# A change to a kernel

A Trainium2 kernel in raw Bass. Each change is traced through the code before it is run; then its result is given, and at the end why.

## The inputs

From the reference program:

~~~python
D_MODEL = 1024
BATCH = 1
SEQ = 128
DEPTH = 2
DEC_BATCH = 1
DEC_SEQ = 256
PAST_LEN = 128
GRID_W = 64
D_MIX = D_MODEL
ATTN_WIDTH = D_MIX // 2
POOL_WIDTH = D_MIX - ATTN_WIDTH
HEAD_DIM = 64
N_HEADS = ATTN_WIDTH // HEAD_DIM
N_KV_HEADS = 2
KV_WIDTH = N_KV_HEADS * HEAD_DIM
POOL_WINDOWS = (2, 4, 8, 16)
N_POOL_GROUPS = len(POOL_WINDOWS)
POOL_GC = POOL_WIDTH // N_POOL_GROUPS
IN_COLS = ATTN_WIDTH + 2 * KV_WIDTH + POOL_WIDTH
D_FF = 2816
N_EXPERTS = 8
TOP_K = 2
D_FF_EXPERT = 2816
N_DENSE = (DEPTH + 1) // 2
N_MOE = DEPTH // 2
Q_BLOCK = 128
ROPE_THETA = 10000.0
EPS = 1e-6
kernel_name = "hybrid_pool_gqa_prefix_diffusion_step"
_drawn_inputs = setup_inputs
def setup_inputs(seed: int = 0) -> dict:
    key = jax.random.key(seed)
    ks = jax.random.split(key, 32)
    f32 = jnp.float32
    def nrm(k, shape, scale=1.0):
        return jax.random.normal(k, shape, f32) * scale
    D = D_MODEL
    return {
        "x_prompt": nrm(ks[0], (BATCH, SEQ, D)),
        "x_sample": nrm(ks[1], (DEC_BATCH, DEC_SEQ, D)),
        "cache_k": nrm(ks[2], (DEC_BATCH, DEPTH, PAST_LEN, N_KV_HEADS, HEAD_DIM)),
        "cache_v": nrm(ks[3], (DEC_BATCH, DEPTH, PAST_LEN, N_KV_HEADS, HEAD_DIM)),
        "c": nrm(ks[4], (DEC_BATCH, D)),
        "c_ctx": nrm(ks[5], (D,)),
        "norm1_w": 1.0 + nrm(ks[6], (DEPTH, D), 0.05),
        "norm2_w": 1.0 + nrm(ks[7], (DEPTH, D), 0.05),
        "ada_w": nrm(ks[8], (DEPTH, D, 6 * D), 0.5 * D ** -0.5),
        "ada_b": nrm(ks[9], (DEPTH, 6 * D), 0.02),
        "w_in": nrm(ks[10], (DEPTH, D, IN_COLS), D ** -0.5),
        "w_o": nrm(ks[11], (DEPTH, D_MIX, D), D_MIX ** -0.5),
        "q_norm_w": 1.0 + nrm(ks[12], (DEPTH, HEAD_DIM), 0.05),
        "k_norm_w": 1.0 + nrm(ks[13], (DEPTH, HEAD_DIM), 0.05),
        "pool_w": nrm(ks[14], (DEPTH, N_POOL_GROUPS, POOL_GC, POOL_GC), POOL_GC ** -0.5),
        "pool_scale": 1.0 + nrm(ks[15], (DEPTH, POOL_WIDTH), 0.1),
        "ffn_w1": nrm(ks[16], (N_DENSE, D, D_FF), D ** -0.5),
        "ffn_w3": nrm(ks[17], (N_DENSE, D, D_FF), D ** -0.5),
        "ffn_w2": nrm(ks[18], (N_DENSE, D_FF, D), D_FF ** -0.5),
        "router_w": nrm(ks[19], (N_MOE, D, N_EXPERTS), D ** -0.5),
        "router_b": nrm(ks[20], (N_MOE, N_EXPERTS), 0.01),
        "moe_w1": nrm(ks[21], (N_MOE, N_EXPERTS, D, D_FF_EXPERT), D ** -0.5),
        "moe_w3": nrm(ks[22], (N_MOE, N_EXPERTS, D, D_FF_EXPERT), D ** -0.5),
        "moe_w2": nrm(ks[23], (N_MOE, N_EXPERTS, D_FF_EXPERT, D), D_FF_EXPERT ** -0.5),
    }
def setup_inputs(seed=0):
    import zlib
    import numpy as np
    out = dict(_drawn_inputs(seed))
    spreads = {}
    factors = {'cache_k': 3.165, 'cache_v': 3.021, 'q_norm_w': 8.0, 'router_b': 22.444}
    for name, (base, spread) in spreads.items():
        noise = np.random.default_rng([zlib.crc32(name.encode()), seed]).standard_normal(out[name].shape)
        drawn = base * np.exp(spread * noise) if base else spread * noise
        out[name] = __import__('jax').numpy.asarray(drawn.astype(out[name].dtype))
    for name, factor in factors.items():
        out[name] = (out[name] * factor).astype(out[name].dtype)
    return out
~~~

## The kernel

This version passes the check below. Parts that the changes do not touch are left out, as marked.

~~~python
import concourse.bass as bass
from concourse import mybir
from contextlib import ExitStack
import numpy as np
P = 128
D = 1024
KD = D // P
DEPTH = 2
N_PROMPT, N_SAMPLE, PAST = 128, 256, 128
N = N_PROMPT + N_SAMPLE
NT = N // P
HD = 64
N_HEADS, N_KV = 8, 2
ATTN = N_HEADS * HD
KV_W = N_KV * HD
POOL_W = D - ATTN
WINDOWS = (2, 4, 8, 16)
NG = len(WINDOWS)
IN_COLS = ATTN + 2 * KV_W + POOL_W
FF = 2816
NF = FF // P
NE = 8
GRID_W = 64
THETA = 10000.0
EPS = 1e-6
SLOTS = 6
SPLIT = 3
UCOLS = 256
UNIT = KD * UCOLS
MODS = 6 * KD
ADA_UNITS = 6 * D // UCOLS
ADA_FIRST = 2 * KD * P // UCOLS
MIX_UNITS = 6 + D // UCOLS
GROUPS = NF // 2
X_WITH = 3
WIDE, EXTRA = 1, P // 4
CAP = N + EXTRA
MORE = 5
PASSES = NE + MORE
def ff_order(first, n):
    out = [(first, 0), (first, 1)]
    for g in range(first, first + n):
        if g + 1 < first + n:
            out += [(g + 1, 0), (g + 1, 1)]
        out.append((g, 2))
    return out
def load_order():
    out = []
    out += [("ada", 0, u) for u in range(ADA_FIRST)]
    for l in range(DEPTH):
        late = [("ada", l, u) for u in range(ADA_FIRST, ADA_UNITS)]
        mix = [("mix", l, u) for u in range(MIX_UNITS)]
        out += mix[:3]
        for i in range(3):
            out += [late[i], mix[3 + i]]
        out += late[3:4] + mix[6:7] + late[4:6] + mix[7:8] + late[6:8] + mix[8:9] + late[8:] + mix[9:]
        if l == 0:
            ff = [("ff", g, k) for g, k in ff_order(0, GROUPS)]
            first = [("ada", 1, u) for u in range(ADA_FIRST)]
            out += ff[:2] + first[:5] + [("ff", 0, 2)] + first[5:] + [u for u in ff[2:] if u != ("ff", 0, 2)]
    out += [("moe", g, k) for g, k in ff_order(0, NE * GROUPS)]
    for p in range(NE, PASSES):
        out += [("moe", g, k) for g, k in ff_order(p * GROUPS, GROUPS)]
    return out
def split_order():
    out = [("mix", 0, u) for u in range(MIX_UNITS)]
    out += [("ff", g, k) for g in range(GROUPS) for k in range(3)]
    out += [("mix", 1, u) for u in range(MIX_UNITS)]
# ... lines 69 to 77 stand in the diff
NQK = NQ + N_KV
NCHUNK = NQK + 1 + NG
def head_chunk(j):
    return NQ + j if j < N_KV else j - N_KV
UNIT_CHUNKS = (2, 4, 6, 7, 9, 11)
def chunk_unit(j):
    u = next(i for i, n in enumerate(UNIT_CHUNKS) if j < n)
    return u, (j - (UNIT_CHUNKS[u - 1] if u else 0)) * P
PAD = max(WINDOWS) // 2
X_BANKS = ((3, 4, 5, 6, 7), (1, 2, 6, 7), (3, 4, 5, 6, 7), (1, 2, 6, 7))
HALF = D // 2
OUT_BANKS = ((3, 4, 5), (2, 6, 7))
DENSE_BANKS = ((6, 4, 2), (7, 5, 3))
HALVES_FIRST = [(t, h) for h in range(2) for t in range(NT)]
TILES_FIRST = [(t, h) for t in range(NT) for h in range(2)]
X_ORDER = (TILES_FIRST, HALVES_FIRST, TILES_FIRST, HALVES_FIRST)
PADW = PAD + N_PROMPT + PAD + N_SAMPLE + PAD
SEQS = ((0, N_PROMPT), (N_PROMPT, N))
PADDED = (PAD, 2 * PAD + N_PROMPT)
STEPS = [(t, j) for t in range(NT) for j in range(NQ)]
NS = len(STEPS)
SCORE_BANKS = ((0, 1), (2, 6))
TURN_BANKS, PV_BANK, POOL_BANK = (3, 4), 5, 4
OUT_HALF = UNIT // 2
OUT_HALVES = 6
ADA_STEPS = ADA_FIRST + NQ
OUT_PARTS = 4 * NT
OUT_FREES = (2 * NT, 3 * NT, 4 * NT)
C_ID, C_ONE, C_BLK, C_PERM, C_TRI = 0, P, 2 * P, 3 * P, 4 * P
C_IOTA = 5 * P
C_RANK = C_IOTA + N
C_SEL = C_RANK + NE
C_TIE = C_SEL + 2
C_ROW = C_TIE + NE
C_LIM = C_ROW + 2 * NE
C_EPS = C_LIM + 2 * NE
N_CONST = C_EPS + 1
M_COS, M_SIN, M_INV = 0, N_SAMPLE, 2 * N_SAMPLE
N_MTAB = M_INV + NG * N
def constants():
    c = np.zeros((P, N_CONST), np.float32)
    i = np.arange(P)
    c[:, C_ID:C_ID + P] = np.eye(P)
    c[:, C_ONE:C_ONE + P] = 1.0
    c[:, C_BLK:C_BLK + P] = (i[:, None] // HD == i[None, :] // HD)
    nf = HD // 4
    half = (i // nf) % 2
    partner = np.where(half == 0, i + nf, i - nf)
    c[partner, C_PERM + i] = np.where(half == 0, -1.0, 1.0)
    c[:, C_TRI:C_TRI + P] = (i[:, None] < i[None, :])
    c[:, C_IOTA:C_IOTA + N] = np.arange(N)[None, :]
    c[:, C_RANK:C_RANK + NE] = (NE - np.arange(NE))[None, :]
    for j in range(4):
        c[32 * j, C_SEL] = c[32 * j + 1, C_SEL + 1] = 1.0
    e = np.arange(NE)
    c[:, C_TIE:C_TIE + NE] = np.where(e == 0, NE * 2 * N, NE - 1 - e)[None, :]
    c[:, C_EPS] = D * EPS
    lim = P + EXTRA * (e == WIDE)
    c[:, C_LIM:C_LIM + 2 * NE] = np.concatenate([lim, lim + P])[None, :]
    c[:, C_ROW:C_ROW + 2 * NE] = np.concatenate([e * CAP + lim, e * CAP + lim + P])[None, :]
    m = np.zeros((P, N_MTAB), np.float32)
    inv = (np.float32(THETA) ** (-np.arange(nf, dtype=np.float32) / np.float32(nf))).astype(np.float32)
    t = np.arange(N_SAMPLE)
    pos = np.stack([(t // GRID_W), (t % GRID_W)]).astype(np.float32)
    ang = pos[(i % HD) // (2 * nf)] * inv[i % nf][:, None]
    m[:, M_COS:M_COS + N_SAMPLE] = np.cos(ang)
    m[:, M_SIN:M_SIN + N_SAMPLE] = np.sin(ang)
    for g, w in enumerate(WINDOWS):
# ... lines 146 to 151 left out
def build(nc, x_prompt, x_sample, cache_k, cache_v, c, c_ctx, norm1_w, norm2_w, ada_w, ada_b,
# ... lines 153 to 163 left out
    with ctx:
# ... lines 165 to 169 left out
        w_hi = sb("w_hi", [P, SPLIT, UNIT], f32r)
        w_lo = sb("w_lo", [P, SPLIT, UNIT], f32r)
# ... lines 172 to 194 left out
        xs = nc.dram_tensor("tokens_by_expert", [NE * CAP, D], f32, kind="Internal").ap()
        gm = nc.dram_tensor("gate_rows", [DEPTH, 2, 2 * KD, P], f32, kind="Internal").ap()
# ... lines 197 to 211 left out
        qn = part(arena, 0, NQK, N)
        raw = part(arena, 2304, N_KV, N)
        sq = part(arena, 3456, 3, N)
        hr = part(arena, 4608, N_KV, N)
        v_new = part(arena, 5376, NT, KV_W)
        vT = part(arena, 5760, N)
        diff = part(arena, 6144, NG, N)
        upad = part(arena, 7680, NG, PADW)
        win = part(arena, 9312, 2, PADW)
        rope_a = part(arena, 10128, 2, N_SAMPLE)
        rope_b = part(arena, 10640, 2, N_SAMPLE)
        k_nat = part(arena, 11152, N_KV, P)
        kc_nat = part(arena, 11408, DEPTH, N_KV * P)
        vc = part(arena, 11920, DEPTH, KV_W)
        kcT = part(arena, 12176, N_KV, PAST)
        probs = part(arena, 2304, 2, 2, N)
        probsT = part(arena, 3840, 2, N)
        g_nat = part(arena, 6144, UCOLS)
        silu_h = part(arena, 6400, UCOLS)
        zeros = part(arena, 10128, D)
        h_nat = part(arena, 7040, NT, D)
        onehot = part(arena, 6144, NT, P)
        g_tok = part(arena, 6528, UCOLS)
        silu_tok = part(arena, 6784, UCOLS)
        xg = part(arena, 7040, 2, D)
        y_tok = part(arena, 9088, 2, D)
        lgT = part(arena, 11136, N)
        over = part(arena, 11520, 3, MORE, 2 * NE)
        flags = part(arena, 11760, 8, 2 * NE)
        ranks = part(arena, 12016, 5, NE)
        pairs = part(arena, 12056, 2, NE, NE)
        low, high = slice(0, P // 2), slice(P // 2, P)
        quarters = [slice(i * EXTRA, (i + 1) * EXTRA) for i in range(4)]
        y_x = part(arena, 3072, D // 4)
        silu_x = part(arena, 3584, P)
        g_x = part(arena, 3840, P)
        x_x = part(arena, 4096, KD, EXTRA)
        gx = part(arena, 4096 + KD * EXTRA, 2, EXTRA)
        y_in = [part(arena, 3072, NT, D), part(arena, 7040, NT, D)]
        gate_row = part(tables, 0, 2, D)
        mtab = part(tables, 0, N_MTAB)
        pw = part(tables, N_MTAB, DEPTH * NG, P)
        bank = [ctx.enter_context(nc.psum_tensor(f"bank{i}", [P, 512], f32)) for i in range(8)]
        ident = const[:, C_ID:C_ID + P]
        ones = const[:, C_ONE:C_ONE + P]
        blocks = const[:, C_BLK:C_BLK + P]
        halves = blocks[:, 0:P:HD]
        perm = const[:, C_PERM:C_PERM + P]
        tri = const[:, C_TRI:C_TRI + P]
        iota = const[:, C_IOTA:C_IOTA + N]
        rank = const[:, C_RANK:C_RANK + NE]
        eps = const[:, C_EPS:C_EPS + 1]
        cond_sel = const[:, C_SEL:C_SEL + 2]
        tie = const[:, C_TIE:C_TIE + NE]
        R_CTX, R_C, R_PS, R_QN, R_KN, R_END = 0, KD, 2 * KD, 2 * KD + DEPTH * NG, 2 * KD + DEPTH * NG + 2, 2 * KD + DEPTH * NG + 4
        def adab(l):
            return cols[:, 0, l * MODS:(l + 1) * MODS]
        def normw(n):
            a = DEPTH * MODS + (n % 2) * DEPTH * KD + (n // 2) * KD
            return cols[:, 0, a:a + KD]
        slot_full = [sem(f"slot_full{s}") for s in range(SLOTS)]
        def slot(u):
            return ring[:, RING_AT[u] % SLOTS, :]
        def block(u):
            return slot(u).rearrange("p (k n) -> p k n", k=KD)
        def full(u):
            return slot_full[RING_AT[u] % SLOTS]
# ... lines 279 to 294 stand in the diff
                    return t(u).rearrange("p (c r n) -> p c r n", r=2, n=HD)
                if u[0] == "mix" and u[2] == 3:
                    return t(u).rearrange("p (k n) -> p k n", k=KD)[:, :, 0:KV_W]
                return t(u)
            return view
        def raw_of(u):
            if u[0] == "mix" and u[2] == 0:
                return slot(u)[:, 0:KD * KV_W].rearrange("p (c n) -> p c n", n=HD).unsqueeze(2).to_broadcast(
                    (P, KD * N_KV, 2, HD))
            return whole(slot)(u)
        def mixed(t, j, tile):
            if tile == 0 and j < 2:
                return (g_hi, g_lo)[t][:, j, :]
            return (a_hi, a_lo)[t][:, j, tile * P:(tile + 1) * P]
        ADA_SUMS = UCOLS - 4 * ADA_FIRST
        s_x, s_const, s_mtab, s_rows, s_pw, s_cache, s_router = map(
            sem, ("x_in", "const_in", "mtab_in", "rows_in", "pw_in", "cache_in", "router_in"))
        s_xna, s_xnv, s_xnT = sem("x_normed_act"), sem("x_normed_dve"), sem("x_normed_turned")
        s_colsT, s_cols, s_cond = sem("cols_transposed"), sem("cols_kept"), sem("cond_silu")
        s_pad = sem("pads_zeroed")
        s_dve, s_pool = sem("dve_step"), sem("pool_step")
        per = lambda name, n=DEPTH: [sem(f"{name}{i}") for i in range(n)]
        s_ada, s_mod, s_apk, s_apm = per("ada_done"), per("mod_ready"), per("ada_kept"), per("ada_summed")
        s_c0 = sem("cond_zeroed")
        s_hi, s_lo = per("weights_hi", SPLIT), per("weights_lo", SPLIT)
        s_naf, s_nhi = per("norm_affine", 2), sem("norm_hi")
        s_ym, s_res, s_nsq, s_nvar, s_nstd, s_nrs, s_nh = map(sem, (
            "y_gated", "x_added", "norm_squares", "norm_var", "norm_std", "norm_rstd", "norm_out"))
        s_proj = per("proj_done")
        s_sq, s_var, s_kqn, s_qw, s_qk = map(sem, ("squares", "head_var", "k_normed", "q_weighted", "qk_ready"))
        s_qss, s_qvar, s_qstd = map(sem, ("q_sums", "q_var", "q_std"))
        s_raw, s_ss, s_std, s_rot, s_ra = map(sem, ("raw_kept", "head_sum", "head_std", "rotated", "rope_cos"))
        s_u, s_v, s_kt, s_kn = map(sem, ("u_kept", "v_kept", "k_transposed", "k_nat_kept"))
        s_kct, s_kck, s_vT, s_vn = map(sem, ("cache_transposed", "cache_kept", "vT_kept", "v_transposed"))
        s_d, s_pool_mm, s_pooled, s_pool_hi = map(sem, ("pool_diff", "pool_product", "pooled", "pooled_hi"))
        s_sc, s_mx, s_ex, s_pn, s_pt, s_ptk, s_pv, s_av, s_ah = map(sem, (
            "scores", "score_max", "probs_exp", "probs_normed", "probs_transposed", "probsT_kept",
            "pv_done", "attn_kept", "attn_hi"))
        s_wo = sem("wo_done")
        s_oh_h = sem("output_hi_half")
        s_out, s_kv = sem("stores"), per("kv_stores")
        S = {n: sem(f"ff_{n}") for n in ("first", "up", "silu", "mul", "tr", "g_hi", "g_lo", "down")}
        def item(g, s):
            return g * NT + s + 1
        s_hnt, s_hnk = sem("h_nat_transposed"), sem("h_nat_kept")
        s_lgT, s_lgk, s_lg, s_dl, s_ed, s_sel, s_posd = map(sem, (
            "logitsT", "logitsT_kept", "logits", "top2_gap", "top2_exp", "selected", "positions"))
        s_cnt = sem("expert_counts")
        s_oh, s_gd, s_dest, s_info = map(sem, ("onehot_ready", "gathered", "destinations", "passes_listed"))
        s_z, s_zero, s_xs = sem("zeros_ready"), sem("tokens_zeroed"), sem("tokens_scattered")
        s_xg = per("tokens_loaded", 2)
        s_xgt, s_ah2, s_al2 = sem("tokens_transposed"), sem("tokens_hi"), sem("tokens_lo")
        s_gTt, s_gT, s_gm, s_gr = map(sem, ("gates_turned", "gatesT_kept", "gate_rows_stored", "gate_rows_loaded"))
        s_first, s_up, s_silu, s_mul, s_gt, s_gh, s_gl, s_down = map(sem, (
            "moe_up_half", "moe_up", "moe_silu", "moe_mul", "moe_g_transposed", "moe_g_hi", "moe_g_lo", "moe_down"))
        s_ya, s_yv, s_ys = sem("y_kept_act"), sem("y_kept_dve"), per("y_stored", 2)
        s_order = sem("experts_ranked")
        s_xk, s_xup, s_xsilu, s_xmul, s_xgT, s_xgk, s_xdown, s_xy, s_xys = map(sem, (
            "extra_tokens_kept", "extra_up", "extra_silu", "extra_mul", "extra_g_transposed", "extra_g_kept",
            "extra_down", "extra_y_kept", "extra_y_stored"))
        s_end = sem("passes_done")
        s_yin, s_c2, s_comb = per("y_back", NT), sem("second_scaled"), sem("combined")
        N_ROW_LOADS, N_CACHE_LOADS = 10, 3 * DEPTH
        def turned(p, i):
            return 2 * (p - 1) + i + 1 + (p > WIDE)
        X_TURNED = turned(WIDE, 1) + 1
        def x_count(n, t, h):
# ... lines 362 to 364 left out
        def loaded(p):
            return 16 * ((p + 1) // 2 + (p > WIDE and (p - WIDE) % 2))
        def token_bank(p):
            return bank[4 if p == WIDE + 1 else 3]
# ... lines 369 to 383 left out
        def _(sp):
            def free(u):
# ... lines 386 to 392 left out
                if before[0] == "moe" and before[1] // GROUPS == WIDE:
# ... lines 394 to 398 left out
            def ff_unit(u, g, w1, w3, w2):
                free(u)
                kind = u[2]
                if kind < 2:
                    dst = slot(u).rearrange("p (k m n) -> p k m n", k=KD // 2, m=2)
                    r = kind * (D // 2)
                    for m, w in enumerate((w1, w3)):
# ... lines 406 to 411 left out
            def mix(l, u):
# ... lines 413 to 417 left out
                elif u < 3:
                    columns(m, w_in[l], (u - 1) * UCOLS)
                elif u == 3:
                    columns(m, w_in[l], ATTN + KV_W, KV_W)
                elif u < 6:
# ... lines 423 to 431 left out
            def tokens(p, row):
                sp.wait_ge(s_xs, 16 * 2 * NT)
                sp.wait_ge(s_gd, 2)
                if p == WIDE + 1:
                    sp.wait_ge(s_xgt, X_TURNED)
                elif p >= 3:
# ... lines 438 to 440 left out
            for u in RING[:RING_AT[("moe", 0, 0)]]:
# ... lines 442 to 447 left out
                elif u[0] == "mix":
# ... lines 449 to 459 left out
            for u in RING[RING_AT[("moe", 0, 0)]:RING_AT[("moe", NE * GROUPS, 0)]]:
# ... lines 461 to 467 left out
                if g == G_LOAD and u[2] == 2 and p + 1 < NE:
                    tokens(p + 1, xs[(p + 1) * CAP:(p + 1) * CAP + P, :])
                    if p + 1 == WIDE:
                        at = WIDE * CAP + P
                        sp.dma_start(xg[quarters[0], 1 - WIDE % 2, :], xs[at:at + EXTRA, :]
                                     ).then_inc(s_xg[1 - WIDE % 2], 16)
            sp.wait_ge(s_info, 1)
            def more(p):
# ... lines 476 to 480 left out
                for u in RING[RING_AT[("moe", p * GROUPS, 0)]:RING_AT[("moe", p * GROUPS, 0)] + 3 * GROUPS]:
# ... lines 482 to 500 left out
        def _(pe):
# ... lines 502 to 637 left out
            def values(l, s):
# ... lines 639 to 644 left out
                for kt, v in enumerate(vs):
# ... lines 646 to 681 left out
            def output(l):
# ... lines 683 to 685 left out
                for h in range(2):
                    for kh in range(2):
# ... lines 688 to 691 left out
                        elif h == 1 and kh == 0:
                            pe.wait_ge(s_gT, l + 1)
                        wh, wl = (t(u).rearrange("p (k n) -> p k n", k=KD // 2) for t in (hi_of, lo_of))
                        for t in range(NT):
# ... lines 696 to 699 left out
                            last.then_inc(s_wo, 1)
# ... lines 701 to 703 left out
                            elif h == 0 and kh == 0 and t == 1:
# ... lines 705 to 792 left out
            def turn_extra():
                pe.wait_ge(s_xg[1 - WIDE % 2], 16)
                for k in range(KD):
                    last = tr(bank[3][:, k * EXTRA:(k + 1) * EXTRA], xg[quarters[0], 1 - WIDE % 2, k * P:(k + 1) * P],
                              ident[quarters[0], quarters[0]])
                last.then_inc(s_xgt, 1)
            def up(G):
                p, g = divmod(G, GROUPS)
                tile = slice(p % 2 * P, p % 2 * P + P)
                for k in range(KD):
                    u = ("moe", G, k // 4)
# ... lines 804 to 809 left out
                    if k == 3:
                        last.then_inc(s_first, 1)
                last.then_inc(s_up, 1)
            def up_extra(g):
                G = WIDE * GROUPS + g
# ... lines 815 to 818 left out
                for k in range(KD):
                    w = slot(("moe", G, k // 4)).rearrange("p (k n) -> p k n", k=KD // 2)[:, k % 4, :]
                    for i, rows_ in enumerate(quarters):
# ... lines 822 to 827 left out
            def down_extra(g):
                w = slot(("moe", WIDE * GROUPS + g, 2)).rearrange("p (f n) -> p f n", f=2)
                pe.wait_ge(s_xgk, g + 1)
                if g == 0:
                    pe.wait_ge(s_yv, WIDE)
                for f in range(2):
                    for i, rows_ in enumerate(quarters):
# ... lines 835 to 837 left out
            def down(G):
                p, g = divmod(G, GROUPS)
                u = ("moe", G, 2)
                wait_split(u)
                pe.wait_ge(s_gl, G + 1)
                if g == 0 and p >= 2:
                    pe.wait_ge(s_ya, p - 1)
                    pe.wait_ge(s_yv, p - 1)
                    if p == WIDE + 1:
# ... lines 847 to 855 left out
                last.then_inc(s_down, 1)
            def passes(groups):
                for G in groups:
                    p, g = divmod(G, GROUPS)
                    up(G)
                    if p == WIDE:
                        up_extra(g)
                    if G > groups[0]:
                        down(G - 1)
                        if (G - 1) // GROUPS == WIDE:
# ... lines 866 to 870 left out
                    if p == WIDE:
                        turn_extra_g(g)
                    if g in G_TOK and p + 1 < NE:
                        i = g - G_TOK[0]
                        if i == 0 and p == WIDE:
                            pe.wait_ge(s_ya, WIDE)
# ... lines 877 to 879 left out
                    if G == WIDE * GROUPS - 1:
                        pe.wait_ge(s_al2, 2 * WIDE + 2)
# ... lines 882 to 915 left out
        def _(act):
# ... lines 917 to 938 left out
            def hi(u, freed):
                wait_unit(act, u)
                if freed:
                    act.wait_ge(*freed)
                A(whole(hi_of)(u), raw_of(u), ACT.Copy).then_inc(hi_count(u)[0], 1)
            def mix_hi(l, u):
                def used(l, v):
                    if v < 0:
                        return (S["first"], GROUPS) if v == -3 else ((S["up"], S["down"])[v + 2], NT * GROUPS)
                    return (s_proj[l], UNIT_CHUNKS[v]) if v < 6 else (s_wo, l * OUT_PARTS + (v - 5) * NT)
                hi(("mix", l, u), used(l, u - 3) if u >= 3 or l == 1 else None)
# ... lines 950 to 970 left out
            def norm_out(n):
                sh = 0 if n % 2 == 0 else 3 * KD
                act.wait_ge(s_mod[n // 2], n % 2 + 1)
                for k in range(KD + 1):
                    if k < KD and k % 2 == 0:
                        act.wait_ge(s_xnT, n * KD + k + 1)
                        for q, (a, b) in enumerate(SEQS):
# ... lines 978 to 1039 left out
                        n = N_PROMPT if t == 0 else N
                        ada_keep(l, ADA_STEPS + s, bank[7])
                        act.wait_ge(s_mx, l * NS + s + 1)
                        for i in range(2):
                            h = t * N_HEADS + 2 * j + i
                            last = A(probs[:, s % 2, i, 0:n], bank[SCORE_BANKS[s % 2][i]][:, 0:n], ACT.Exp,
                                     bias=att[:, s % 2, 2 + i:3 + i], scale=rq[:, 3, h:h + 1],
                                     accum_out=att[:, s % 2, 4 + i:5 + i])
                        last.then_inc(s_ex, 1)
                    if s >= 2:
                        t, j = STEPS[s - 2]
                        act.wait_ge(s_pv, l * NS + s - 1)
                        A(mixed(0, j, t), bank[PV_BANK][:, 0:P], ACT.Copy).then_inc(s_ah, 1)
                    if s < OUT_HALVES:
                        out_hi(l, *divmod(s, 2))
                    if s < NG:
                        keep_pooled(l, s)
                    if 1 <= s <= NS:
                        act.wait_ge(s_pt, l * NS + s)
                        if STEPS[s - 1][0] == 0:
                            last = A(probsT[:, :, 0:P], bank[TURN_BANKS[0]][:, 0:2 * P].rearrange(
                                "p (i n) -> p i n", i=2), ACT.Copy)
                        else:
                            for i in range(2):
                                last = A(probsT[:, i, :], bank[TURN_BANKS[i]][:, 0:N], ACT.Copy)
                        last.then_inc(s_ptk, 1)
                    if s == 2:
                        store_kv(l)
            def pooling(l):
                for g in range(NG):
                    act.wait_ge(s_pool_mm, l * NG + g + 1)
                    A(a_hi[:, NQ + g, :], bank[g % 2][:, 0:N], ACT.Copy,
                      scale=cols[:, 1, R_PS + l * NG + g:R_PS + l * NG + g + 1]).then_inc(s_pool_hi, 1)
            def dense_hi(g, kind):
                if g == 0:
                    freed = (s_wo, OUT_FREES[kind])
                elif kind == 0:
                    freed = (S["first"], g)
                else:
                    freed = ((S["up"], S["down"])[kind - 1], item(g - 1, NT - 1))
                hi(("ff", g, kind), freed)
            def dense():
                load_table(ACT.Silu)
                for g in range(GROUPS):
                    for s in range(NT):
                        if s == NT - 1:
                            if g + 1 < GROUPS:
                                dense_hi(g + 1, 0)
                            else:
                                mix_hi(1, 0)
                                squares(2, 0, 0)
                                squares(2, 0, 1)
                        act.wait_ge(S["up"], item(g, s))
                        A(silu_h, bank[0][:, 0:UCOLS], ACT.Silu).then_inc(S["silu"], 1)
                        if s == NT - 1 and g + 1 < GROUPS:
                            dense_hi(g + 1, 1)
                        if s == 0:
                            dense_hi(g, 2)
                        act.wait_ge(S["tr"], item(g, s))
                        A(g_hi[:], bank[1][:, 0:UCOLS].rearrange("p (f n) -> p f n", f=2), ACT.Copy
                          ).then_inc(S["g_hi"], 1)
                load_table(ACT.Sqrt)
                for t in range(1, NT + 1):
                    if t < NT:
                        squares(2, t, 0)
                        squares(2, t, 1)
# ... lines 1106 to 1112 stand in the diff
                A(a_hi[:, 4 * i:4 * i + 4, tile], src[:, :].rearrange("p (k n) -> p k n", k=4), ACT.Copy
                  ).then_inc(s_ah2, 1)
            def keep_y(p):
                act.wait_ge(s_down, (p + 1) * GROUPS)
                if p >= 2:
                    act.wait_ge(s_ys[p % 2], 16 * (p // 2))
                A(y_tok[:, p % 2, 0:512], bank[4 + p % 2 * 2][:, :], ACT.Copy).then_inc(s_ya, 1)
                if p == WIDE:
                    act.wait_ge(s_xdown, GROUPS)
                    A(y_x, bank[5][:, 0:D // 4], ACT.Copy).then_inc(s_xy, 1)
            def store_y(p):
                act.wait_ge(s_ya, p + 1)
                act.wait_ge(s_yv, p + 1)
                if p == 0:
                    act.wait_ge(s_xs, 16 * 2 * NT)
                act.dma_start(xs[p * CAP:p * CAP + P, :], y_tok[:, p % 2, :]).then_inc(s_ys[p % 2], 16)
                if p == WIDE:
                    act.wait_ge(s_xy, 1)
                    for i, rows_ in enumerate(quarters):
                        act.dma_start(xs[p * CAP + P:p * CAP + P + EXTRA, i * D // 4:(i + 1) * D // 4], y_x[rows_, :]
                                      ).then_inc(s_xys, 16)
            def keep_extra():
                act.wait_ge(s_xgt, X_TURNED)
                A(x_x, bank[3][:, 0:KD * EXTRA].rearrange("p (k n) -> p k n", k=KD), ACT.Copy).then_inc(s_xk, 1)
            def passes(groups, static):
                for G in groups:
# ... lines 1139 to 1144 stand in the diff
                        moe_hi(G + 1, 1)
# ... lines 1146 to 1152 stand in the diff
                        act.wait_ge(s_xgT, g + 1)
                        A(gx, bank[3][:, UCOLS:UCOLS + 2 * EXTRA].rearrange("p (f n) -> p f n", f=2), ACT.Copy
                          ).then_inc(s_xgk, 1)
                    if static and p >= 1:
                        if g == 0:
                            keep_y(p - 1)
                        elif g == 1:
                            store_y(p - 1)
                    if g in G_TOK and p + 1 < NE:
                        i = g - G_TOK[0]
                        tokens_hi(p + 1, i, (s_xgt, turned(p + 1, i)), token_bank(p + 1))
                    if G == WIDE * GROUPS - 1:
                        keep_extra()
            for l in range(DEPTH):
                if l == 0:
                    ada_keep(0, 0, bank[0])
                    ada_keep(0, 1, bank[1])
                    for t, h in TILES_FIRST:
                        squares(0, t, h)
                    ada_keep(0, 2, bank[0])
                    load_table(ACT.Sqrt)
                    for t in range(NT):
                        norm_std(0, t)
                    ada_keep(0, 3, bank[1])
                    for t in range(NT):
                        norm_times(0, t)
                    for u in range(4, ADA_FIRST):
                        ada_keep(0, u, bank[u % 2])
                    mix_hi(0, 0)
                norm_out(2 * l)
                projections(l)
                attention(l)
                pooling(l)
                n = 2 * l + 1
                keep_gates(l)
                mix_hi(l, 9)
                act.wait_ge(s_kv[l], 32)
                (dense_hi, moe_hi)[l](0, 0)
                for t in range(NT):
                    squares(n, t, 0)
                (dense_hi, moe_hi)[l](0, 1)
                load_table(ACT.Sqrt)
                squares(n, 0, 1)
                squares(n, 1, 1)
                norm_std(n, 0)
                squares(n, 2, 1)
                for t in range(NT):
                    if l == 0:
                        ada_keep(1, t, bank[4 + t % 2])
                    norm_times(n, t)
                    if t + 1 < NT:
                        norm_std(n, t + 1)
                if l == 0:
                    ada_keep(1, 3, bank[5])
                norm_out(n)
                if l == 0:
                    dense()
            act.wait_ge(s_lgT, 1)
            act.wait_ge(s_router, 32)
            A(lgT[0:NE, :], bank[4][0:NE, 0:N], ACT.Identity, bias=rb[:, 0:1]).then_inc(s_lgk, 1)
            load_table(ACT.Exp)
            act.wait_ge(s_dl, 1)
            A(rsmall[:, 3, :], rsmall[:, 2, :], ACT.Exp).then_inc(s_ed, 1)
            load_table(ACT.Silu)
            for i in range(2):
                tokens_hi(0, i, (s_gd, i + 1), bank[3 - i])
# ... lines 1219 to 1221 left out
            def more(p):
                for i in range(2):
                    tokens_hi(p, i, (s_xgt, turned(p, i)), token_bank(p))
                moe_hi(p * GROUPS, 0)
                moe_hi(p * GROUPS, 1)
# ... lines 1227 to 1234 left out
        def _(pool):
# ... lines 1236 to 1259 left out
            for l in range(DEPTH):
# ... lines 1261 to 1271 left out
                for g, w in enumerate(WINDOWS):
                    pool.wait_ge(s_u, l * NG + g + 1)
                    u = upad[:, g, :]
                    lo, hi = 1, PADW
                    step(tt(win[:, 0, lo:hi], u[:, lo - 1:hi - 1], u[:, lo:hi], ALU.add))
                    at, n = 0, 2
                    while n < w:
                        h = n // 2
                        lo, hi = lo + h, hi - h
                        step(tt(win[:, 1 - at, lo:hi], win[:, at, lo - h:hi - h],
                                win[:, at, lo + h:hi + h], ALU.add))
# ... lines 1283 to 1321 left out
        def _(dve):
# ... lines 1323 to 1361 left out
            def norm_affine(n, k):
                sh = 0 if n % 2 == 0 else 3 * KD
                dve.wait_ge(s_xnT, n * KD + k + 1)
                for q, (a, b) in enumerate(SEQS):
# ... lines 1366 to 1493 left out
            def add_output(l, t, h):
                dve.wait_ge(s_wo, l * OUT_PARTS + (2 * h + 1) * NT + t + 1)
# ... lines 1496 to 1538 left out
            def destinations():
# ... lines 1540 to 1545 left out
                step(V.tensor_tensor(posb, bank[6][:, 0:NT * NE].rearrange("p (t n) -> p t n", t=NT),
                                     base.unsqueeze(1).to_broadcast((P, NT, NE)), ALU.add))
                for c_, chosen in enumerate((sel1, sel2)):
                    step(V.tensor_tensor(pick, posb, chosen, ALU.mult))
                    step(V.reduce_sum(m(5), pick, AX.X))
                    last = V.tensor_copy(dest[:, c_, :], m(5))
                    if c_ == 0:
                        step(last)
                last.then_inc(s_dest, 1)
            def order_experts():
                for at, what in ((3, iota[:, 0:NE]), (4, bank[7][:, 0:NE])):
                    if at == 3:
                        step(V.tensor_tensor(pairs[:, 0], place.unsqueeze(1).to_broadcast((P, NE, NE)),
                                             iota[:, 0:NE].unsqueeze(2).to_broadcast((P, NE, NE)), ALU.is_equal))
                    step(V.tensor_tensor(pairs[:, 1], pairs[:, 0], what.unsqueeze(1).to_broadcast((P, NE, NE)),
                                         ALU.mult))
                    step(V.reduce_sum(ranks[:, at, :], pairs[:, 1], AX.X))
                V.tensor_copy(info[:, 1 + 2 * MORE:1 + 2 * MORE + NE], ranks[0:1, 3, :]).then_inc(s_order, 1)
            def list_passes():
                f = lambda i: flags[0:1, i, :]
                for j in range(2):
                    last = V.tensor_tensor(flags[0:1, 0, j * NE:(j + 1) * NE], ranks[0:1, 4, :],
                                           const[0:1, C_LIM + j * NE:C_LIM + (j + 1) * NE], ALU.is_gt)
                step(last)
                at = 0
                for w in (1, 2, 4, 8):
                    V.tensor_copy(flags[0:1, at + 1, 0:w], flags[0:1, at, 0:w])
                    step(V.tensor_tensor(flags[0:1, at + 1, w:], flags[0:1, at, w:], flags[0:1, at, :2 * NE - w],
                                         ALU.add))
                    at += 1
                V.tensor_copy(info[:, 0:1], flags[0:1, at, 2 * NE - 1:2 * NE])
                step(V.tensor_tensor(f(5), f(at), f(0), ALU.mult))
                mine = over[0:1, 0, :, :]
                step(V.tensor_tensor(mine, f(5).unsqueeze(1).to_broadcast((1, MORE, 2 * NE)),
                                     iota[0:1, 1:MORE + 1].unsqueeze(2).to_broadcast((1, MORE, 2 * NE)), ALU.is_equal))
                for j in range(2):
                    V.tensor_copy(flags[0:1, 6, j * NE:(j + 1) * NE], ranks[0:1, 3, :])
                for j, tab in enumerate((const[0:1, C_ROW:C_ROW + 2 * NE], flags[0:1, 6, :])):
                    step(V.tensor_tensor(over[0:1, 1 + j, :, :], mine, tab.unsqueeze(1)
                                         .to_broadcast((1, MORE, 2 * NE)), ALU.mult))
                    step(V.reduce_sum(flags[0:1, 7 - 2 * j, 0:MORE], over[0:1, 1 + j, :, :], AX.X))
                    last = V.tensor_copy(info[:, 1 + j * MORE:1 + (j + 1) * MORE], flags[0:1, 7 - 2 * j, 0:MORE])
                last.then_inc(s_info, 1)
            def tokens_lo(p, i, src):
                dve.wait_ge(s_ah2, 2 * p + i + 1)
                tile = slice(p % 2 * P, p % 2 * P + P)
                V.tensor_tensor(a_lo[:, 4 * i:4 * i + 4, tile], src[:, :].rearrange("p (k n) -> p k n", k=4),
                                a_hi[:, 4 * i:4 * i + 4, tile].bitcast(f32), ALU.subtract).then_inc(s_al2, 1)
            def keep_y(p):
                dve.wait_ge(s_down, (p + 1) * GROUPS)
                if p >= 2:
                    dve.wait_ge(s_ys[p % 2], 16 * (p // 2))
                V.tensor_copy(y_tok[:, p % 2, 512:D], bank[5 + p % 2 * 2][:, :]).then_inc(s_yv, 1)
            def passes(groups, static):
                for G in groups:
                    p, g = divmod(G, GROUPS)
                    if G + 1 in groups:
                        lo(("moe", G + 1, 0))
                    dve.wait_ge(s_silu, G + 1)
                    V.tensor_tensor(g_tok, silu_tok, bank[G % 2][:, UCOLS:2 * UCOLS], ALU.mult).then_inc(s_mul, 1)
                    if G + 1 in groups:
                        lo(("moe", G + 1, 1))
                    if p == WIDE:
                        dve.wait_ge(s_xsilu, g + 1)
                        V.tensor_tensor(g_x[high, :], silu_x[high, :], bank[3][high, 0:P], ALU.mult
                                        ).then_inc(s_xmul, 1)
                    lo(("moe", G, 2))
# ... lines 1613 to 1625 stand in the diff
                    if g in G_TOK and p + 1 < NE:
                        tokens_lo(p + 1, g - G_TOK[0], token_bank(p + 1))
            for l in range(DEPTH):
                if l == 0:
                    for t in range(NT):
                        norm_times(0, t)
                    modulation(0, 0)
                    lo(("mix", 0, 0))
                norm_out(2 * l)
                projections(l)
                attention(l)
                modulation(l, 1)
                pooling(l)
                lo(("mix", l, 9))
                for t in range(NT):
                    add_output(l, t, 0)
                for k in range(2):
                    lo((("ff", "moe")[l], 0, k))
                add_output(l, 0, 1)
                add_output(l, 1, 1)
                norm_times(2 * l + 1, 0)
                add_output(l, 2, 1)
                norm_times(2 * l + 1, 1)
                norm_times(2 * l + 1, 2)
                norm_out(2 * l + 1)
                if l == 0:
                    modulation(1, 0)
                    dense()
            routing()
            tokens_lo(0, 0, bank[3])
            tokens_lo(0, 1, bank[2])
            passes(range(NE * GROUPS), True)
            keep_y(NE - 1)
            def more(p):
                for i in range(2):
                    tokens_lo(p, i, token_bank(p))
                lo(("moe", p * GROUPS, 0))
                lo(("moe", p * GROUPS, 1))
                passes(one_pass(p), False)
                keep_y(p)
            more_passes(dve, more)
            dve.wait_ge(s_gr, 128)
            for t in range(NT):
                y = y_in[0][:, t, :]
                dve.wait_ge(s_c2, t + 1)
                step(V.scalar_tensor_tensor(y, y, gates[:, 0, t:t + 1], y_in[1][:, t, :], ALU.mult, ALU.add))
                step(V.tensor_tensor(y, y, gate_row[:, min(t, 1), :], ALU.mult))
                V.tensor_tensor(x_tok[:, t, :], x_tok[:, t, :], y, ALU.add).then_inc(s_comb, 1)
_INS = ("x_prompt", "x_sample", "cache_k", "cache_v", "c", "c_ctx", "norm1_w", "norm2_w", "ada_w", "ada_b",
        "w_in", "w_o", "q_norm_w", "k_norm_w", "pool_w", "pool_scale", "ffn_w1", "ffn_w3", "ffn_w2",
        "router_w", "router_b", "moe_w1", "moe_w3", "moe_w2")
_OUTS = ((1, N_PROMPT, D), (1, N_SAMPLE, D), (1, DEPTH, N_PROMPT, N_KV, HD), (1, DEPTH, N_PROMPT, N_KV, HD))
def kernel(**inputs):
    import concourse.bacc as bacc
    from concourse.bass_utils import run_bass_kernel_spmd
    nc = bacc.Bacc("TRN2", target_bir_lowering=False, num_devices=1)
    arrays, args = {}, []
    tables = dict(zip(("const_tab", "mix_tab"), constants()))
    for name in _INS + tuple(tables):
        a = np.ascontiguousarray(tables[name] if name in tables else inputs[name])
        arrays[f"in_{name}"] = a
        args.append(nc.dram_tensor(f"in_{name}", a.shape, mybir.dt.from_np(a.dtype), kind="ExternalInput").ap())
    for i, shape in enumerate(_OUTS):
        args.append(nc.dram_tensor(f"out_{i}", shape, mybir.dt.float32, kind="ExternalOutput").ap())
    build(nc, *args)
    r = run_bass_kernel_spmd(nc, [arrays], core_ids=[0])
    return tuple(r.results[0][f"out_{i}"] for i in range(len(_OUTS)))
~~~

## The check

Each version is built for the chip and then run in the instruction-level simulator with its race detector on. The run must end, and the outputs must be finite and agree with the reference within bounds. A version can fail by a data race, a semaphore race, a deadlock, NaN or inf, wrong values, a read of memory that it has not written, or a refusal by the build. The simulator fills memory that was never written with NaN and refuses most reads of bytes that still belong to an earlier tile.

## Change 1, to the kernel above

~~~diff
--- before.py
+++ after.py
@@ -69,9 +69,17 @@
     return out + [("moe", g, k) for g in range(PASSES * GROUPS) for k in range(3)]
 def n_loads(u):
     return 2 if u[0] in ("ff", "moe") and u[2] < 2 else 1
+LAST = ("moe", NE * GROUPS - 1, 2)
+def split_places():
+    out, used = {}, [0] * SPLIT
+    for i, u in enumerate(split_order()):
+        j = (i - 2 if u == LAST else i) % SPLIT
+        used[j] += 1
+        out[u] = j, used[j]
+    return out
 RING = load_order()
 RING_AT = {u: i for i, u in enumerate(RING)}
-SPLIT_AT = {u: i for i, u in enumerate(split_order())}
+SPLIT_AT = split_places()
 LANDED = {u: sum(n_loads(RING[j]) for j in range(i % SLOTS, i + 1, SLOTS)) for i, u in enumerate(RING)}
 G_TOK, G_LOAD = (8, 9), 5
 NQ = ATTN // P
@@ -279,16 +287,16 @@
         def wait_unit(eng, u):
             eng.wait_ge(full(u), 16 * LANDED[u])
         def split_count(sems, u):
-            return sems[SPLIT_AT[u] % SPLIT], SPLIT_AT[u] // SPLIT + 1
+            return sems[SPLIT_AT[u][0]], SPLIT_AT[u][1]
         def hi_count(u):
-            j = SPLIT_AT[u] % SPLIT
-            skipped = sum(SPLIT_AT[v] % SPLIT == j and SPLIT_AT[v] < SPLIT_AT[u]
+            j, n = SPLIT_AT[u]
+            skipped = sum(SPLIT_AT[v][0] == j and SPLIT_AT[v][1] < n
                           for v in (("mix", l, 6 + i) for l in range(DEPTH) for i in range(3)))
-            return s_hi[j], SPLIT_AT[u] // SPLIT + 1 - skipped
+            return s_hi[j], n - skipped
         def hi_of(u):
-            return w_hi[:, SPLIT_AT[u] % SPLIT, :]
+            return w_hi[:, SPLIT_AT[u][0], :]
         def lo_of(u):
-            return w_lo[:, SPLIT_AT[u] % SPLIT, :]
+            return w_lo[:, SPLIT_AT[u][0], :]
         def whole(t):
             def view(u):
                 if u[0] == "mix" and u[2] == 0:
@@ -1106,7 +1114,13 @@
                     norm_std(2, t - 1)
                     norm_times(2, t - 1)
             def moe_hi(G, kind):
-                hi(("moe", G, kind), ((s_first, s_up, s_down)[kind], G) if G else (s_wo, OUT_PARTS + OUT_FREES[kind]))
+                if ("moe", G, kind) == LAST:
+                    freed = s_first, G + 1
+                elif (G, kind) == (NE * GROUPS, 0):
+                    freed = s_down, G
+                else:
+                    freed = (s_first, s_up, s_down)[kind], G
+                hi(("moe", G, kind), freed if G else (s_wo, OUT_PARTS + OUT_FREES[kind]))
             def tokens_hi(p, i, ready, src):
                 act.wait_ge(*ready)
                 tile = slice(p % 2 * P, p % 2 * P + P)
@@ -1139,6 +1153,8 @@
                     p, g = divmod(G, GROUPS)
                     if G + 1 in groups:
                         moe_hi(G + 1, 0)
+                    if ("moe", G, 2) == LAST:
+                        moe_hi(G, 2)
                     act.wait_ge(s_up, G + 1)
                     A(silu_tok, bank[G % 2][:, 0:UCOLS], ACT.Silu).then_inc(s_silu, 1)
                     if G + 1 in groups:
@@ -1146,7 +1162,8 @@
                     if p == WIDE:
                         act.wait_ge(s_xup, g + 1)
                         A(silu_x[high, :], bank[3][low, 0:P], ACT.Silu).then_inc(s_xsilu, 1)
-                    moe_hi(G, 2)
+                    if ("moe", G, 2) != LAST:
+                        moe_hi(G, 2)
                     act.wait_ge(s_gt, G + 1)
                     A(g_hi[:], bank[2][:, 0:UCOLS].rearrange("p (f n) -> p f n", f=2), ACT.Copy).then_inc(s_gh, 1)
                     if p == WIDE:
@@ -1613,13 +1630,13 @@
                     dve.wait_ge(s_gh, G + 1)
                     V.tensor_tensor(g_lo[:], bank[2][:, 0:UCOLS].rearrange("p (f n) -> p f n", f=2),
                                     g_hi[:].bitcast(f32), ALU.subtract).then_inc(s_gl, 1)
-                    if G == 0:
+                    if G == 1:
                         destinations()
-                    elif G == 1:
+                    elif G == 4:
+                        order_experts()
+                    elif G == WIDE * GROUPS + 1:
                         gate_weights()
-                    elif G == 2:
-                        order_experts()
-                    elif G == 3:
+                    elif G == WIDE * GROUPS + 2:
                         list_passes()
                     if static and p >= 1 and g == 0:
                         keep_y(p - 1)
~~~

### Trace

**Step 1. The diff, hunk by hunk.**
- Hunk 1: `LAST` and `split_places()`. `SPLIT_AT` becomes a map from unit to (place, count).
- Hunk 2: `split_count`, `hi_count`, `hi_of` and `lo_of` read that pair. They govern `w_hi`, `w_lo`, `s_hi` and `s_lo`.
- Hunk 3: `moe_hi` gets new freeing waits for `LAST` and for (88, 0).
- Hunks 4 and 5: ACT splits `LAST` before the Silu of G = 87 and no longer after it.
- Hunk 6: on DVE, `destinations` moves from G = 0 to 1, `order_experts` from 2 to 4, `gate_weights` from 1 to 12, and `list_passes` from 3 to 13. These touch banks 6 and 7, `ranks`, `pairs`, `flags`, `over`, `info`, `s_dest`, `s_order` and `s_info`.

**Step 2. Places and counts.** `MIX_UNITS` is 6 + 4 = 10 and the dense units number 33, so unit ("moe", G, k) has index 53 + 3G + k. Kind 0 falls in place 2, kind 1 in place 0, kind 2 in place 1. `LAST` is ("moe", 87, 2), index 316. Its old place is 1; its new one is (316 − 2) % 3 = 2. Every earlier index still gets `i % 3` with count `i // 3 + 1`, so the mix and dense units are unchanged. In place 2 the sequence is (87, 0) with count 105, `LAST` with 106, (88, 0) with 107. In place 1, (86, 2) is followed directly by (88, 2). The counts are per place and dense, as the semaphores need.

**Step 3. Does `hi_count` still subtract the right skips?** The skipped units are mix 6, 7 and 8 of each layer, whose places and counts did not move. The test `SPLIT_AT[v][1] < n` within one place matches the old index comparison. ACT traces (87, 0), `LAST`, (88, 0) in that order, and DVE's `lo` calls keep that order too, so the increments on `s_hi[2]` and `s_lo[2]` come from one engine each in count order. A second meaning for a wait value does not arise.

**Step 4. May ACT overwrite place 2 with `LAST`?** Its occupant is (87, 0). `up(87)` reads kind 0 for k = 0..3 because `u = ("moe", G, k // 4)`, and the increment at `if k == 3: last.then_inc(s_first, 1)` makes `s_first` 88. The wait is `s_first, G + 1`, which is 88. The Trainium skill states that matmuls complete in program order, so the increment on the last of k = 3 covers all readers. DVE's `lo` of `LAST` is issued after its `g_tok` multiply. That multiply waits for `s_silu` 88, which ACT raises only after its own `s_first` wait. Thus `w_lo` place 2 is also free of PE by then.

**Step 5. Is `s_first` 88 reachable while ACT stands there?** At G = 86 ACT has issued `moe_hi(87, 0)` and `moe_hi(87, 1)`, and has passed `s_gt` 87 and written `g_hi`. PE therefore has the transposes of 86 behind it and goes on to `up(87)`, whose first half needs only kind 0. DVE's `lo((87, 0))` stands at the head of its G = 86 trip. `down(86)` comes after `up(87)`. The load of `LAST` reuses the ring slot six entries back: the tail is (86,0), (86,1), (85,2), (87,0), (87,1), (86,2), (87,2), so (86, 0) must be released, and it is long split. No cycle shows here.

**Step 6. The unit after `LAST`.** (88, 0) goes into place 2 and waits for `s_down` 88, the increment of `down(87)`, the only reader of `LAST`. ACT meets that in `more(8)`, after the static passes; `keep_y` for pass 7 also needs `s_down` 88. (88, 1) waits for `s_up` 88 over (87, 1). (88, 2) waits for `s_down` 88 over (86, 2), stricter than necessary but already met. (89, 0) waits for `s_first` 89 over (88, 0). For p = 9 the wait on (99, 0) is `s_first` 99 over (98, 0). Each is consistent.

**Step 7. Other readers of the pair.** `free`, `wait_split` and `lo` are among the lines left out. Any use of `SPLIT_AT` as an integer there would fail in Python, but none is visible.

**Step 8. `destinations` at G = 1.** It reads `bank[6]`. During pass 0 the banks written are 0 and 1 (`up`), 2 (transposes), 3 (tokens), 4 and 5 (`down`). Bank 6 is next written by `down(11)`, which waits for `s_gl` 12, raised by DVE in its G = 11 trip. The later `s_dest` delays the scatter, `s_xs` and SP's `tokens(1)`, which SP meets at unit (5, 2). DVE's G = 1 trip needs units no later than (2, 1), queued earlier, so SP's stop cannot starve it.

**Step 9. `order_experts` at G = 4.** It reads `bank[7]`, also untouched until `down(11)`. DVE's trip 4 uses (5, 0), (5, 1) and (4, 2). Could SP wait for `s_order` before loading these? Where SP waits is not printed; the place that needs the order is pass 1, whose first unit (11, 0) is far later, since `tie` fixes expert 0 first. `tokens(1)` at (5, 2) also follows all three in the ring, after (6, 0) and (6, 1). `pairs` at 12056–12183 and `ranks` at 12016–12055 lie clear of `xg` (7040–9087) and `y_tok` (9088–11135).

**Step 10. `gate_weights` at G = 12.** It used to precede `order_experts` and now follows it. Its body and scratch are unseen. The printed use of `gates` is the final combine, long after. `order_experts` reads `place`, `iota` and bank 7, which do not look like gate values.

**Step 11. `list_passes` at G = 13.** It reads `ranks` rows 3 and 4, written at G = 4 through `step`ped reductions. `over` (11520–11759) and `flags` (11760–11887) overlap neither `y_x`, `silu_x`, `g_x`, `x_x`, `gx` nor `y_tok`. `sp.wait_ge(s_info, 1)` stands after the static passes, so a raise in pass 1 is early enough. `info` columns from the two routines are disjoint: 0–10 here, 11–18 there.

**Step 12. Weighing.** No printed line yields a fault. The riskiest new access is ACT's write of `LAST` into place 2 of `w_hi` while `up(87)` runs; `freed = s_first, G + 1` closes it, and `s_down, G` closes its successor. What remains uncertain is the unseen body of `gate_weights` and the unseen waits on `s_order`. The forecast is a pass.

Verdict before the run: it passes the check (chance of passing: 85 in 100).

### Result

The version passed the check. It also gave the right result on a Trainium2 chip.

## Why change 1 passed

A near version failed with a data race:

~~~text
RaceCondition: Single-core race (core 0)
WRITE(w_hi) without proper synchronization with prior op READ(w_hi) which is DVE instruction #1021, but this WRITE is only synchronized with DVE instructions through #1020.
Prior Instruction I-19001 : DVE TensorTensor wait:S[weights_hi0]>=104 out=[dt.float32r@w_lo_set:[[6144, 128], [1, 2048]]] in=[dt.float32@ring_set+4096:[[12288, 128], [1, 2048]], dt.float32@w_hi_set:[[6144, 128], [1, 2048]]] op=AluOpType.subtract  update:S[weights_lo0]++1
[cut]
~~~

From that version to this one:

~~~diff
--- before.py
+++ after.py
@@ -74,5 +74,5 @@
     out, used = {}, [0] * SPLIT
     for i, u in enumerate(split_order()):
-        j = 0 if u == LAST else i % SPLIT
+        j = (i - 2 if u == LAST else i) % SPLIT
         used[j] += 1
         out[u] = j, used[j]
~~~

The riskiest point is ACT splitting `LAST` into `w_hi` before the Silu of G = 87, freed by `freed = s_first, G + 1`, that is `s_first` at 88. PE raises that after k = 3, so only kind 0, (87, 0), has been consumed. The line `j = (i - 2 if u == LAST else i) % SPLIT` sends `LAST` to (316 − 2) % 3 = 2, exactly the place of (87, 0). DVE's `lo` of (87, 0) also reads `w_hi` there. PE needs its result before k = 0, though the wait in `up` is left out, so `s_first` 88 most likely covers that read too.

The near version used `j = 0`, the place of (87, 1), index 315. That unit serves k = 4 to 7, which `s_first` does not cover. The message fits: a DVE subtract reading `w_hi` at offset 0 and waiting for `weights_hi0` at 104. The count of (87, 1) is 315 // 3 + 1 = 106, less two skipped units in place 0 (indices 6 and 51), giving 104. The printed part of the message does not name the write; it is ACT's copy of `LAST`, since the next later write to place 0, (88, 1), waits for `s_up` 88 and so comes after `up(87)` has used both parts of (87, 1). It was ordered after DVE #1020 but not after #1021, that read.

The deciding rule comes from the message: a write must be ordered after every earlier read of those bytes, DVE's included. The near version on a chip: not run.

The trace in hindsight. Steps 2 and 4 decided it, pairing place 2 with `s_first` 88. Step 6 is false in "the only reader of `LAST`": DVE's `lo` also reads `w_hi` for `LAST`, and `down(87)` needs that low part first. Step 8 is false in "needs units no later than (2, 1)": the G = 1 trip also runs `lo(("moe", G, 2))` on (1, 2), queued after (2, 1), though still before (5, 2). Step 4 closes the `w_hi` write on PE alone and passes over DVE's read of (87, 0), the kind of access the near version's message names. Steps 7, 9 and 10 leaned on left-out bodies and waits; the pass settles those doubts for the simulator, and the chip run gave the right result.

To carry over. When a split buffer's slot is reassigned and freed by an earlier signal, list every reader of the slot's occupant, including the engine that derives the low part from the high part, and check that the signal follows each of them.
